# A change to a kernel

A Trainium2 kernel in Tile for eight cores. Each change is traced through the code before it is run; then its result is given, and at the end why.

## The inputs

From the reference program:

~~~python
D_MODEL = 1024
BATCH = 1
SEQ = 256
DEPTH = 2
EPS = 1e-6
Q_BLOCK = 128
RET_HEADS = 4
RET_DK = 128
RET_DV = 256
RET_CHUNK = 128
DIFF_HEADS = 8
DIFF_DH = 64
MLA_HEADS = 16
MLA_Q_LORA = 256
MLA_KV_LORA = 128
MLA_NOPE = 64
MLA_ROPE = 32
MLA_V = 64
ROPE_THETA = 10000.0
REL_BUCKETS = 32
REL_MAX_DIST = 128
D_FF = 4 * D_MODEL
N_BRANCH = 3
RET_QK_W = RET_HEADS * RET_DK
RET_V_W = RET_HEADS * RET_DV
DIFF_QK_W = 2 * DIFF_HEADS * DIFF_DH
DIFF_V_W = DIFF_HEADS * 2 * DIFF_DH
MLA_QH = MLA_NOPE + MLA_ROPE
MLA_KVH = MLA_NOPE + MLA_V
MLA_V_W = MLA_HEADS * MLA_V
IN_SPLITS = (RET_QK_W, RET_QK_W, RET_V_W, RET_V_W,
             DIFF_QK_W, DIFF_QK_W, DIFF_V_W,
             MLA_Q_LORA, MLA_KV_LORA, MLA_ROPE,
             N_BRANCH * D_MODEL)
D_IN = sum(IN_SPLITS)
kernel_name = 'hybrid_gated_retention_diffattn_mla_block'
_drawn_inputs = setup_float32
def setup_float32(seed: int = 0) -> dict:
    key = jax.random.key(0)
    ks = jax.random.split(key, 32)
    f32 = jnp.float32
    def w(k, shape, fan_in):
        return jax.random.normal(k, shape, f32) * fan_in ** -0.5
    def gain(k, shape):
        return 1.0 + 0.05 * jax.random.normal(k, shape, f32)
    L = DEPTH
    return {
        'x': jax.random.normal(ks[0], (BATCH, SEQ, D_MODEL), f32),
        'rel_bias': 0.5 * jax.random.normal(ks[1], (REL_BUCKETS, DIFF_HEADS), f32),
        'pre_mix_g': gain(ks[2], (L, D_MODEL)),
        'w_in': w(ks[3], (L, D_MODEL, D_IN), D_MODEL),
        'w_ret_o': w(ks[4], (L, RET_V_W, D_MODEL), RET_V_W),
        'lambda_q1': 0.1 * jax.random.normal(ks[5], (L, DIFF_DH), f32),
        'lambda_k1': 0.1 * jax.random.normal(ks[6], (L, DIFF_DH), f32),
        'lambda_q2': 0.1 * jax.random.normal(ks[7], (L, DIFF_DH), f32),
        'lambda_k2': 0.1 * jax.random.normal(ks[8], (L, DIFF_DH), f32),
        'diff_subln_g': gain(ks[9], (L, 2 * DIFF_DH)),
        'w_diff_o': w(ks[10], (L, DIFF_V_W, D_MODEL), DIFF_V_W),
        'mla_q_norm_g': gain(ks[11], (L, MLA_Q_LORA)),
        'w_mla_uq': w(ks[12], (L, MLA_Q_LORA, MLA_HEADS * MLA_QH), MLA_Q_LORA),
        'mla_kv_norm_g': gain(ks[13], (L, MLA_KV_LORA)),
        'w_mla_ukv': w(ks[14], (L, MLA_KV_LORA, MLA_HEADS * MLA_KVH), MLA_KV_LORA),
        'w_mla_o': w(ks[15], (L, MLA_V_W, D_MODEL), MLA_V_W),
        'w_out': w(ks[16], (L, D_MODEL, D_MODEL), D_MODEL),
        'post_mix_g': gain(ks[17], (L, D_MODEL)),
        'pre_mlp_g': gain(ks[18], (L, D_MODEL)),
        'w_up': w(ks[19], (L, D_MODEL, D_FF), D_MODEL),
        'w_down': w(ks[20], (L, D_FF, D_MODEL), D_FF),
        'post_mlp_g': gain(ks[21], (L, D_MODEL)),
    }
def setup_float32(seed=0):
    import zlib
    import numpy as np
    out = dict(_drawn_inputs(seed))
    spreads = {}
    factors = {'mla_q_norm_g': 5.84, 'mla_kv_norm_g': 3.135}
    for name, (base, spread) in spreads.items():
        noise = np.random.default_rng([zlib.crc32(name.encode()), seed]).standard_normal(out[name].shape)
        drawn = base * np.exp(spread * noise) if base else spread * noise
        out[name] = __import__('jax').numpy.asarray(drawn.astype(out[name].dtype))
    for name, factor in factors.items():
        out[name] = (out[name] * factor).astype(out[name].dtype)
    return out
def setup_inputs():
    return {k: jnp.asarray(v).astype(jnp.bfloat16) for k, v in setup_float32(0).items()}
~~~

## The kernel

This version passes the check below. Parts that the changes do not touch are left out, as marked.

~~~python
import math
import ml_dtypes
import numpy as np
import concourse.bass as bass
from concourse import mybir
BF = mybir.dt.bfloat16
F32 = mybir.dt.float32
F16 = mybir.dt.float16
FR = mybir.dt.float32r
AF = mybir.ActivationFunctionType
OP = mybir.AluOpType
GROUPS = [list(range(8))]
# ... lines 13 to 15 left out
OFF_RQ, OFF_RK, OFF_RV, OFF_RG = 0, 512, 1024, 2048
OFF_DQ, OFF_DK, OFF_DV = 3072, 4096, 5120
OFF_LAT, OFF_GATE = 6144, 6560
# ... lines 19 to 29 left out
def _consts():
    f = np.float32
    bf = np.zeros((128, 1024), f)
# ... lines 33 to 57 left out
    fc = np.zeros((128, 512), f)
# ... lines 59 to 63 left out
    mt = np.concatenate([c, c, s, s], 0)
# ... lines 65 to 73 left out
    kt = np.zeros((8, 64, 64), f)
    for r in range(8):
        cols = np.concatenate([np.arange(16 * r, 16 * r + 16), 128 + np.arange(16 * r, 16 * r + 16)])
        kt[r, :, 0:32] = np.tile(mt[0:32], (2, 1))[:, cols]
        kt[r, :, 32:64] = np.tile(mt[32:64], (2, 1))[:, cols]
    return bf.astype(ml_dtypes.bfloat16), fc.astype(np.float16), mt.astype(f), dt.astype(np.float16), kt
LOG = []
class Sched:
    HOP = {"same": 0.12, "cross": 0.22}
    def __init__(self, banks):
        self.free = {}
# ... lines 85 to 89 left out
    def add(self, prio, gen, t0=0.0):
        self.chains.append(dict(prio=prio, gen=gen, ready=t0, pend=t0, eng=None, cur=None, waiting=None))
    def advance(self, c):
        while True:
# ... lines 94 to 101 left out
            elif k == "join":
# ... lines 103 to 109 left out
    def run(self):
# ... lines 111 to 114 left out
        while live:
# ... lines 116 to 130 left out
            for c in live:
                if c["cur"][0] == "wait":
                    continue
                kw = c["cur"][4]
                if len(kw.get("alloc", ())) > len(self.banks):
                    continue
                pick = None
                for cand in (c["cur"][1:4], *kw.get("alt", ())):
# ... lines 139 to 144 left out
                hop = 0.0 if c["eng"] is None else (self.HOP["cross"] if c["eng"] != eng else 0.0 if eng == "PE" else self.HOP["same"])
                rd = c["ready"] + hop
                if kw.get("alloc"):
                    rd = max(rd, sorted(self.banks)[len(kw["alloc"]) - 1][0] + 0.2)
                st = max(rd, self.free.get(eng, 0.0))
                per.setdefault(eng, []).append((st, c))
# ... lines 151 to 158 left out
            eng, dur, fn = c["pick"]
            kw = c["cur"][4]
            if eng == "PE" and self.filler is not None:
                self.filler(self.free.get(eng, 0.0), st)
            self.free[eng] = st + dur
            LOG.append((round(st,2), round(st+dur,2), eng, c["prio"], getattr(c["gen"],"__name__","?"), round(c["ready"],2)))
            for b in kw.get("alloc", ()):
                self.banks.sort()
                b.i = self.banks.pop(0)[1]
            fn()
            end = st + dur
            for b in kw.get("free", ()):
                self.banks.append([end, b.i])
            if kw.get("side"):
                c["pend"] = max(c["pend"], end)
            else:
                c["ready"] = end
                c["pend"] = max(c["pend"], end)
                c["eng"] = eng
            if "post" in kw:
                kw["post"](end)
# ... lines 180 to 186 stand in the diff
    nc = tc.nc
    out = outs[0]
    pid = nc.sync.partition_id()
    pidv = nc.vector.partition_id()
    pida = nc.scalar.partition_id()
    nc.scalar.preload_act_table_set("natural_log_exp_and_others")
    bf_np, fc_np, mt_np, dt_np, kt_np = _consts()
    d_bf = nc.inline_tensor(bf_np, name="k_bf")
    d_fc = nc.inline_tensor(fc_np, name="k_fc")
    d_mt = nc.inline_tensor(mt_np, name="k_mt")
    d_dt = nc.inline_tensor(dt_np, name="k_dt")
    d_kt = nc.inline_tensor(kt_np, name="k_kt")
    scratch = nc.dram_tensor("bias_scratch", [128, 384], BF)
    from contextlib import ExitStack
    es = ExitStack()
    es_c = ExitStack()
    with es:
# ... lines 204 to 207 left out
        def T(name, shape, dtype=F32):
            if name not in cache:
                cache[name] = cp.tile(list(shape), dtype, name=name)
            return cache[name]
        NB = 7
        BANK = [ps.tile([128, 512], F32, name=f"bank{i}") for i in range(8)]
        SC = Sched(NB)
        def pv(b, shape=(128, 512), dtype=F32):
            a = BANK[b.i][:]
            if dtype != F32:
                a = a.bitcast(dtype)
            n = 1
            for s in shape[1:]:
                n *= s
            a = a[0:shape[0], 0:n]
            if len(shape) == 3:
                a = a.rearrange("p (a b) -> p a b", b=shape[2])
            elif len(shape) == 4:
# ... lines 226 to 232 stand in the diff
            return ("op", "DVE", 0.07 + cols / (960 * rate), fn, kw)
        def CP(o, i, cols, scale=None, **kw):
            if scale is None:
                alt = lambda: nc.vector.tensor_copy(o(), i())
            else:
                alt = lambda: nc.vector.tensor_scalar(out=o(), in0=i(), scalar1=scale, scalar2=None, op0=OP.mult)
            kw["alt"] = [("DVE", 0.07 + cols / 960, alt)]
            return ("op", "ACT", 0.1 + cols / 1200, lambda: act(o(), i(), AF.Copy, **({} if scale is None else dict(scale=scale))), kw)
        def PO(dur, fn, **kw):
            return ("op", "POOL", dur, fn, kw)
        def act(o, i, f, **kw):
            return nc.scalar.activation(out=o, in_=i, func=f, **kw)
        tt = nc.vector.tensor_tensor
        ts = nc.vector.tensor_scalar
        stt = nc.vector.scalar_tensor_tensor
        mm = nc.tensor.matmul
        cpv = nc.vector.tensor_copy
        RV = [{}, {}]
        FIN = [None, None]
        sem_of, box = {}, {}
        def open_block(l):
            es_c.close()
            new = []
            def buf(ll, key, shape, dtype, shared=True):
                nm = "_".join(str(k) for k in key)
                RV[ll][key] = T(f"rv_{nm}" + ("" if shared else f"_{ll}"), shape, dtype)
                new.append((ll, key))
            for t in range(2):
                if l == 1:
                    buf(0, ("e4", t), [128, 1024], BF, False)
                buf(l, ("h", t), [128, 8, 128], BF)
                buf(l, ("lat", t), [128, 8, 64], FR)
# ... lines 265 to 268 left out
                if l == 1:
                    buf(1, ("e4", t), [128, 1024], BF, False)
# ... lines 271 to 281 left out
        def dst(key):
            return FIN[key[1]][:].rearrange("p a b -> p (a b)") if key[0] == "fin" else RV[key[0]][key[1]][:]
        def SEND(key, src, pat="R p f -> S p R f", kind="repeat"):
            def fn():
# ... lines 286 to 288 left out
            def post(end):
                st = max(end + 0.45, SC.dma)
                SC.dma = st + 0.73
                SC.ev["rv", key] = (st + 0.73 + 0.25, "x")
            return PO(0.15, fn, side=True, post=post)
        loads, ends = [], []
        def ld(o, i, us, depth=3):
            def fn():
                with nc.allow_non_contiguous_dma(reason="one column of a small table"):
                    d = nc.sync.dma_start(out=o(), in_=i())
                if depth > 7:
                    return
                if len(loads) >= depth:
                    tc.add_manual_dep(d.ins, loads[-depth].ins.name,
# ... lines 303 to 305 left out
            return us, fn
        def LD(ev, o, i, us, depth=3):
            us, fn = ld(o, i, us, depth)
            def post(end):
                st = max(end + 1.6, SC.dma)
                if len(ends) >= depth:
                    st = max(st, ends[-depth] + 1.95)
                SC.dma = st + us
                if depth < 8:
                    ends.append(st + us)
                SC.ev[ev] = (st + us + 1.0, "x")
                SC.free["SP"] = max(SC.free["SP"], st - 1.6)
            return ("op", "SP", 0.1, fn, dict(side=True, post=post))
        W = [{}, {}]
        def loader(l):
            w = W[l]
            A = ins["w_in"][l].rearrange("(kt p) n -> p kt n", p=128)
            depth = 3 if l else 4
            def halves(key, o, i, us):
                n = o().shape[1] // 2
                for k in range(2):
                    yield LD((key, l) if k else (key, l, "half"), lambda: o()[:, k * n:k * n + n], lambda: i()[:, k * n:k * n + n],
                             us / 2, depth)
            def cols(key, o, off, n=128, mul=None):
                yield from halves(key, o, lambda: A[:, :, bass.ds((pid * 128 if mul is None else mul) + off, n)], 1.456)
            def after(key):
                return ("wait", ("done", key, 0)) if l else ("join",)
            w["lat"] = T("wlat", [128, 8, 416], BF)
            w["dqk"] = T("wdqk", [128, 2, 8, 128], BF)
# ... lines 335 to 388 stand in the diff
        for t in range(2):
            nc.sync.dma_start(out=xrow[t * 16:t * 16 + 16, :], in_=x0[bass.ds(pid * 16 + 128 * t, 16), :])
        cb = T("cb", [128, 1024], BF)
        nc.scalar.dma_start(out=cb[:], in_=d_bf[:, :])
        gv = [T("gv0", [16, 128], BF), T("gv1", [48, 128], BF), T("gv2", [8, 128], BF)]
        def gl(i, row, n, nm):
            return gv[i][row:row + n, :], ins[nm][:, :].flatten().rearrange("(r c) -> r c", c=128)
        nc.scalar.dma_start(out=gv[0][:], in_=gl(0, 0, 16, "pre_mix_g")[1])
        small = [LD("s0", lambda: gl(2, 2, 4, "mla_q_norm_g")[0], lambda: gl(2, 2, 4, "mla_q_norm_g")[1], 0.05, 8),
                 LD("s1", lambda: gl(2, 6, 2, "mla_kv_norm_g")[0], lambda: gl(2, 6, 2, "mla_kv_norm_g")[1], 0.05, 8),
                 LD("s2", lambda: gl(2, 0, 2, "diff_subln_g")[0], lambda: gl(2, 0, 2, "diff_subln_g")[1], 0.05, 8)]
        small2 = [LD(f"t{i}", lambda i=i, nm=nm: gl(1, 16 * i, 16, nm)[0], lambda i=i, nm=nm: gl(1, 16 * i, 16, nm)[1], 0.05, 8)
                  for i, nm in enumerate(("post_mix_g", "pre_mlp_g", "post_mlp_g"))]
        ident = cb[:, 0:128]
        ones = cb[:, 128:256]
        sel = cb[:, 256:272]
        prot = cb[:, 272:400]
        ohot = cb[0:33, 432:815]
        fc = T("fc", [128, 512], F16)
        mt = T("mt", [128, 256])
        dmask = T("dmask", [128, 384], F16)
# ... lines 410 to 413 left out
        small.append(LD("ktab", lambda: ktab[64:128, :], lambda: d_kt[bass.ds(pid, 1)].rearrange("a p q -> (a p) q"), 0.1, 8))
        with nc.allow_non_contiguous_dma(reason="one column of a small table"):
            nc.scalar.dma_start(out=rbv[0:32, :], in_=ins["rel_bias"][:, bass.ds(pida, 1)])
        small2 += [LD(f"l{i}", lambda i=i: lamv[2 * i:2 * i + 2, :], lambda nm=nm: ins[nm][:, :], 0.05, 8)
                   for i, nm in enumerate(("lambda_q1", "lambda_q2", "lambda_k1", "lambda_k2"))]
        open_block(0)
        es.enter_context(tc.manual_schedule(engines={mybir.EngineType.PE, mybir.EngineType.Activation,
                                                     mybir.EngineType.DVE, mybir.EngineType.Pool,
                                                     mybir.EngineType.SP}))
        def fill(a, b):
# ... lines 424 to 427 left out
            for _ in range(max(n, 0)):
                mm(BANK[7][:], lhsT=ident, rhs=cb[:, 0:512], start=True, stop=True)
# ... lines 430 to 451 left out
        brow = T("dp1", [128, 2, 256], BF)[:].rearrange("p a b -> p (a b)")
        nc.vector.memset(brow[:, 383:384], 0.0)
        B = T("B", [128, 256], BF)
        neglam = T("neglam", [128, 2])
        rcos, rsin = fc[:, 0:256], fc[:, 256:512]
        def gain(base):
            return G[:, base:base + 8].unsqueeze(2).to_broadcast([128, 8, 16])
        def bc(a):
            return a.unsqueeze(1).to_broadcast([128, 8, 16])
        def two(a, p=128):
            return a.unsqueeze(1).to_broadcast([p, 2, 128])
# ... lines 463 to 466 left out
            def f():
                xt = pv(b1, (128, 8, 32), BF)
                for fb in range(8):
                    nc.tensor.transpose(xt[:, fb, :], xrow[:, fb * 128:(fb + 1) * 128], ident[0:32, 0:32])
            yield PE(8, 32, f, alloc=[b1])
            def f():
                nc.tensor.transpose(pv(b2, (128, 16), BF), gv[0][:], ident[0:16, 0:16])
# ... lines 474 to 502 left out
            def f():
                for l in range(2):
                    li = 0.8 - 0.6 * math.exp(-0.3 * l)
                    stt(out=neglam[:, l:l + 1], in0=lexp[:, 2 + l:3 + l], scalar=-li, in1=lexp[:, l:l + 1],
                        op0=OP.add, op1=OP.subtract)
                    ts(out=G[:, 64 + l:65 + l], in0=G[:, 64 + l:65 + l], scalar1=1.0 - li, scalar2=None, op0=OP.mult)
            yield DV(250, f)
            yield ("set", "lambdas")
        def mla_weights(l):
            w = W[l]
            yield ("wait", ("uq", l), ("ukv", l))
# ... lines 514 to 522 left out
        def lat_weights(l):
            w = W[l]
            yield ("wait", ("lat", 0, l), ("lat", 1, l))
# ... lines 526 to 536 left out
        S = {}
        def sumsq(src, t, b, extra=None):
            sq = T(f"sq{t}", [128, 8, 16], BF)
            yield AC(128, lambda: act(sq[:], src(), AF.Square))
            def f():
                if extra is not None:
                    mm(pv(b)[:, 0:16], lhsT=ones, rhs=extra[:], start=True, stop=False)
                for fb in range(8):
                    mm(pv(b)[:, 0:16], lhsT=ones, rhs=sq[:, fb, :], start=fb == 0 and extra is None, stop=fb == 7)
            yield PE(8, 16, f, alloc=[b])
        def expln(src, n, nm, e, cols, free=()):
# ... lines 548 to 550 left out
        def pre(l, t):
            yield ("wait", ("xdone", l, t) if l else "x")
            xg, xhl = T(f"xg{t}", [128, 8, 16]), T(f"xhl{t}", [128, 8, 2, 16], BF)
# ... lines 554 to 564 left out
            def f():
                for k, e in enumerate((eps2, eps2h)):
                    stt(out=em[:, k * 16:k * 16 + 16], in0=pv(b)[:, 0:16], scalar=(2 - k) * EPS / 1024, in1=e[:],
                        op0=OP.mult, op1=OP.add)
            yield DV(100, f, free=[b])
            yield ("set", ("em", l, t))
        def lat(l, t):
            w = W[l]
            yield ("wait", ("xhl", l, t), ("latw", l))
            b, b2 = Bk(), Bk()
            xhl = T(f"xhl{t}", [128, 8, 2, 16], BF)
            def f():
                lp = pv(b, (128, 5, 32))
                for s in range(5):
                    o = lp[:, s, :] if s < 3 else lp[64:128, s, :]
                    for kt in range(8):
                        lw = w["lat"][:, kt, s * 128:s * 128 + 128] if s < 3 else w["latt"][:, kt, (s - 3) * 64:(s - 2) * 64]
                        mm(o, lhsT=lw, rhs=xhl[:, kt].rearrange("p a j -> p (a j)"), start=kt == 0, stop=kt == 7)
# ... lines 583 to 586 left out
            def f():
                v = pv(b, (128, 5, 2, 16))
                cpv(lo[:, 0:3], v[:, 0:3, 1])
                cpv(lo[64:128, 3:5], v[64:128, 3:5, 1])
            yield DV(150, f)
            def f():
                v = pv(b, (128, 5, 2, 16))
                tt(out=u[:, 0:3], in0=v[:, 0:3, 0], in1=lo[:, 0:3], op=OP.add)
                tt(out=u[64:128, 3:5], in0=v[64:128, 3:5, 0], in1=lo[64:128, 3:5], op=OP.add)
            yield DV(150, f, free=[b])
            sq = T(f"lsq{t}", [128, 3, 16], BF)
            yield AC(48, lambda: act(sq[:], u[:, 0:3, :], AF.Square))
            def f():
                m, em = pv(b2), T(f"em{t}", None)
                for o, wt, parts in ((0, ones, (0, 1)), (16, twos, (2,))):
                    mm(m[:, o:o + 16], lhsT=wt, rhs=em[:, o:o + 16], start=True, stop=False)
                    for k in parts:
                        mm(m[:, o:o + 16], lhsT=wt, rhs=sq[:, k, :], start=False, stop=k == parts[-1])
# ... lines 605 to 610 left out
            def f():
                kt = ktab[64:128, :].rearrange("p (a t j) -> p a t j", a=2, t=2)
                g = nc.gpsimd.tensor_tensor
                g(out=k1[64:128, :], in0=u[64:128, 3, :], in1=kt[:, 0, t], op=OP.mult)
                g(out=k2[64:128, :], in0=u[64:128, 4, :], in1=kt[:, 1, t], op=OP.mult)
                g(out=k1[64:128, :], in0=k1[64:128, :], in1=k2[64:128, :], op=OP.add)
                g(out=LS[t][64:128, 3, :], in0=k1[64:128, :], in1=T(f"pre{t}r", [128, 16])[64:128, :], op=OP.mult)
            yield PO(0.6, f, side=True)
            def f():
                for s in range(3):
                    g = G[:, 66 + 2 * l + s:67 + 2 * l + s] if s < 2 else G[:, 70 + l:71 + l]
                    stt(out=LS[t][:, s, :], in0=u[:, s, :], scalar=g, in1=r[:, 0:16] if s < 2 else r[:, 16:32],
                        op0=OP.mult, op1=OP.mult)
# ... lines 624 to 635 left out
        def arrive(l, t):
            if l and t == 0:
                yield ("wait", ("sent", 0, 0, 1), ("sent", 0, 1, 1), ("sent", 0, 2, 1))
            yield ("wait", ("rv", (l, ("h", t))))
            yield ("set", ("hT", l, t))
        def diff_in(l, t):
            w = W[l]
            yield ("wait", ("hT", l, t), ("dq", l), ("dk", l))
            b = Bk()
            def f():
                for i in range(2):
                    proj(pv(b, (128, 2, 128))[:, i, :], w["dqk"][:, i], l, t)
# ... lines 648 to 651 left out
        def vals(l, t):
# ... lines 653 to 660 left out
            yield ("wait", ("dv", l), ("rv", l))
            def f():
                for kt in range(8):
                    mm(pv(b)[:, 0:384], lhsT=hc[:, kt, :], rhs=w["v"][:, kt, :], start=kt == 0, stop=kt == 7)
# ... lines 665 to 675 left out
        def gates0(l, t):
            w = W[l]
            yield ("wait", ("hT", l, t), ("rg", l))
# ... lines 679 to 693 left out
        def gates(l, t):
# ... lines 695 to 698 left out
            yield ("wait", ("hT", l, t), ("rg", l), ("g0", l), ("g1", l), ("g2", l))
# ... lines 700 to 709 left out
        def softmax(Sv, n, bias, scale, nm, t, frees, l=0):
# ... lines 711 to 721 left out
            def f():
                nc.vector.reciprocal(rr[:], ss[:])
                if nm == "d":
                    tt(out=rr[:, 1:2], in0=rr[:, 1:2], in1=neglam[:, l:l + 1], op=OP.mult)
                for c in range(2):
                    ts(out=dg[:, c, :], in0=ident, scalar1=rr[:, c:c + 1], scalar2=None, op0=OP.mult)
            yield DV(500, f)
        def diff(l, t):
            n = 128 * (t + 1)
            yield ("wait", ("dqk", l, 0), ("dqk", l, t), "bias", "lambdas")
            bs = [Bk(), Bk()]
            def f():
                for c in range(2):
                    mm(pv(bs[c])[:, 0:n], lhsT=DQK[c * 64:c * 64 + 64, 0, tsl(t)], rhs=DQK[c * 64:c * 64 + 64, 1, 0:n],
                       start=True, stop=True)
# ... lines 737 to 740 left out
            def f():
                for kb in range(t + 1):
                    for c in range(2):
                        mm(pv(b)[:, kb * 128:kb * 128 + 128], lhsT=p[:, c, kb * 128:kb * 128 + 128], rhs=dg[:, c, :],
                           start=c == 0, stop=c == 1)
# ... lines 746 to 750 left out
            def f():
                for kb in range(t + 1):
                    mm(pv(o)[:, 0:128], lhsT=T(f"v{kb}", None)[:, 0:128], rhs=at[:, kb * 128:kb * 128 + 128],
                       start=kb == 0, stop=kb == t)
            yield PE(t + 1, 128, f, alloc=[o])
            sq = T(f"dsq{t}", [128, 128], BF)
# ... lines 757 to 765 left out
        def ret(l, t):
            w = W[l]
            n = 128 * (t + 1)
            yield ("wait", ("hT", l, t), ("rq", l), ("rk", l), "fc", "dmask")
            b, b2 = Bk(), Bk()
            def f():
                for i in range(2):
                    proj(pv(b, (128, 2, 128))[:, i, :], w["rqk"][:, i], l, t)
# ... lines 774 to 785 left out
            def f():
                for kb in range(t + 1):
                    for i, r in enumerate((t1, t2)):
                        mm(pv(b3)[:, kb * 128:kb * 128 + 128], lhsT=RK[:, tsl(kb)], rhs=r[:, 0], start=i == 0, stop=i == 1)
# ... lines 790 to 794 left out
            def f():
                for hh in range(2):
                    for kb in range(t + 1):
                        mm(pv(o, (128, 2, 128))[:, hh, :], lhsT=T(f"v{kb}", None)[:, 128 + hh * 128:256 + hh * 128],
                           rhs=at[:, kb * 128:kb * 128 + 128], start=kb == 0, stop=kb == t)
            yield PE(2 * t + 2, 128, f, alloc=[o])
            sq, ro, ra = T(f"rsq{t}", [128, 2, 128], BF), T(f"ro{t}", [128, 128]), T(f"ra{t}", [128, 128], BF)
            yield AC(256, lambda: act(sq[:], pv(o, (128, 2, 128)), AF.Square))
            m = Bk()
            def f():
                for hh in range(2):
                    mm(pv(m)[:, 0:128], lhsT=ones, rhs=sq[:, hh, :], start=hh == 0, stop=hh == 1)
# ... lines 807 to 814 left out
        def mla(l, t):
            w = W[l]
            n = 128 * (t + 1)
            yield ("wait", ("rv", (l, ("lat", t))), ("mw", l), "mt")
# ... lines 819 to 822 left out
            def f():
                for i in range(2):
                    nc.gpsimd.tensor_copy(MK[64:128, i, tsl(t)].rearrange("p (r j) -> p r j", r=8), lv[64:128, 3])
# ... lines 826 to 846 left out
            def f():
                for i in range(2):
                    mm(pv(s, (128, 2, 256))[:, i, 0:n], lhsT=Q[:, i, :], rhs=MK[:, i, 0:n], start=True, stop=True)
            yield PE(2, n, f, alloc=[s])
            def f():
                mm(pv(b3)[:, 0:128].rearrange("p (h e) -> p h e", h=2), lhsT=lc[:],
                   rhs=w["ukv"][:].rearrange("p (h e) -> p h e", h=2)[:, :, 64:128], start=True, stop=True)
# ... lines 854 to 862 left out
            def f():
                for i in range(2):
                    for kb in range(t + 1):
                        mm(pv(b4, (128, 2, 256))[:, i, kb * 128:kb * 128 + 128], lhsT=p[:, i, kb * 128:kb * 128 + 128],
                           rhs=dg[:, i, :], start=True, stop=True)
# ... lines 868 to 871 left out
            def f():
                for i in range(2):
                    for kb in range(t + 1):
                        mm(pv(b5)[i * 64:i * 64 + 64, 0:128], lhsT=T(f"mv{kb}", None)[:, i * 64:i * 64 + 64],
                           rhs=at[:, i, kb * 128:kb * 128 + 128], start=kb == 0, stop=kb == t)
            yield PE(2 * t + 2, 128, f, alloc=[b5])
            ma = T(f"ma{t}", [128, 128], BF)
            yield CP(lambda: ma[:], lambda: pv(b5)[:, 0:128], 128, free=[b5])
            yield SEND((l, ("e1", 2, t)), lambda: ma[:], "R (m j) f -> S (R m) j f")
            yield ("set", ("sent", l, 2, t))
        def wo(l, b, t):
            w = W[l]
            yield ("wait", ("rv", (l, ("e1", b, t))), ("ge", l, t), (f"o{b}", l))
            k = Bk()
            def f():
                for r8 in range(8):
                    mm(pv(k)[:, 0:128], lhsT=w["o"][:, b, r8, :], rhs=RV[l]["e1", b, t][:, r8, :], start=r8 == 0, stop=r8 == 7)
            yield PE(8, 128, f, alloc=[k])
            yield ("set", ("done", f"o{b}", l, t))
            gi = (2, 1, 3)[b]
            m = T(f"mg{b}{t}", [128, 128])
            yield DV(128, lambda: tt(out=m[:], in0=pv(k)[:, 0:128], in1=T(f"ge{t}", None)[:, gi * 128:gi * 128 + 128], op=OP.mult),
                     free=[k])
            first = S.setdefault(("mg", l, t), [])
# ... lines 896 to 902 left out
            if last:
                yield DV(128, lambda: tt(out=s[:], in0=a[:], in1=m[:], op=OP.add))
            else:
                yield PO(0.4, lambda: nc.gpsimd.tensor_tensor(out=s[:], in0=a[:], in1=m[:], op=OP.add))
                yield ("set", ("m2", l, t))
            if last:
                yield ("set", ("mg", l, t))
        def outp(l, t):
            w = W[l]
            yield ("wait", ("mg", l, t), ("out", l))
            snd = T(f"snd{t}", [128, 1024], BF)
            b = [Bk(), Bk()]
            for hf in range(2):
                yield PE(1, 512, lambda: mm(pv(b[hf]), lhsT=T(f"ms1{t}", None)[:], rhs=w["out"][:, hf * 512:hf * 512 + 512],
                                            start=True, stop=True), alloc=[b[hf]])
                yield CP(lambda: snd[:, hf * 512:hf * 512 + 512], lambda: pv(b[hf]), 512, free=[b[hf]], side=True)
            yield ("join",)
            yield ("set", ("done", "out", l, t))
            yield SEND((l, ("e2", t)), lambda: snd[:], "R (S p) f -> S (R p) f", "rearrange")
        def reduce(l, kind, t, b):
            yield ("wait", ("rv", (l, (kind, t))))
            def f():
                for fb in range(8):
                    mm(pv(b, (128, 8, 16))[:, fb, :], lhsT=RV[l][kind, t][:, fb * 128:fb * 128 + 128], rhs=sel, start=True, stop=True)
            yield PE(8, 16, f, alloc=[b])
        def post_mix(l, t):
            b, bm = Bk(), Bk()
            Y = lambda: pv(b, (128, 8, 16))
            yield from reduce(l, "e2", t, b)
            yg, x2 = T(f"yg{t}", [128, 8, 16]), T(f"x2{t}", [128, 8, 16], BF)
# ... lines 933 to 935 left out
            yield DV(128, lambda: tt(out=xg3[:], in0=x[t][:], in1=gain(32 + l * 8), op=OP.mult), side=True)
            yield from sumsq(Y, t, bm)
            yield DV(128, lambda: tt(out=yg[:], in0=Y(), in1=gain(16 + l * 8), op=OP.mult), side=True)
            yield DV(128, lambda: tt(out=yh[:], in0=yg[:], in1=gain(32 + l * 8), op=OP.mult), side=True)
            yield from expln(lambda: pv(bm)[:, 0:16], 1024, f"pm{t}", -0.5, 16, [b, bm])
            yield DV(128, lambda: tt(out=yh[:], in0=yh[:], in1=bc(r[:]), op=OP.mult))
            yield DV(128, lambda: tt(out=x2[:], in0=yh[:], in1=xg3[:], op=OP.add))
            yield SEND((l, ("x", t)), lambda: x2[:].rearrange("p f j -> p (f j)"))
            yield DV(128, lambda: tt(out=yg[:], in0=yg[:], in1=bc(r[:]), op=OP.mult))
            yield DV(128, lambda: tt(out=x[t][:], in0=x[t][:], in1=yg[:], op=OP.add))
            yield ("set", ("xsent", l, t))
            bm2 = Bk()
            yield from sumsq(lambda: x[t][:], t, bm2)
            e1, e4 = T(f"e1q{t}", [128, 16]), T(f"e4q{t}", [128, 16], BF)
# ... lines 950 to 955 stand in the diff
            yield ("set", ("open", 0))
            yield ("wait", ("sent4", 1, 0), ("sent4", 1, 1))
            yield PO(0.1, open_final)
            yield ("set", "openf")
        def mlp(l, t):
# ... lines 961 to 968 stand in the diff
                    def f():
                        for kt in range(8):
# ... lines 971 to 994 stand in the diff
            yg = T(f"yg{t}", [128, 8, 16])
            yield DV(128, lambda: tt(out=yg[:], in0=Y(), in1=gain(48 + l * 8), op=OP.mult), side=True)
            yield ("wait", ("r4", l, t))
            yield from sumsq(Y, t, bm, T(f"e4q{t}", None))
            mL, r = T(f"plL{t}", [128, 16]), T(f"plr{t}", [128, 16])
# ... lines 1000 to 1019 stand in the diff
        def done(l):
            for k in ("lat", "dqk", "v", "rqk", "g", "o", "out"):
                for j in (("o0", "o1", "o2") if k == "o" else (k,)):
                    yield ("wait", ("done", j, l, 0), ("done", j, l, 1))
                yield ("set", ("done", k, l))
        SC.free["SP"] = 9.5
        SC.dma = 11.0
        T0 = 11.5
        SC.filler = fill
        SC.add(0, loader(0), 9.5)
        SC.add(0, setup(), T0)
        SC.add(0.6, tables(), 12.8)
        SC.add(2.9, lambdas(), T0)
        SC.add(3, gains(1, 48, 16, ("t0", "t1", "t2")), T0)
        SC.add(0.5, gains(2, 8, 64, ("s0", "s1", "s2")), T0)
        for l in range(2):
            SC.add(8, mla_weights(l), T0)
# ... lines 1037 to 1047 stand in the diff
            yield ("wait", ("loads", 0))
            yield from loader(1)
        SC.add(0, second())
        end = SC.run()
        print("modelled", end)
        [print("EV", round(v[0],2), k) for k, v in sorted(SC.ev.items(), key=lambda z: z[1][0])]
        [print("OP", *o) for o in LOG]
        for t in range(2):
            nc.sync.dma_start(out=out[0, tsl(t), :], in_=dst(("fin", t)))
~~~

## The check

Each version is built for the chip and then run in the instruction-level simulator with its race detector on. The run must end, and the outputs must be finite and agree with the reference within bounds. A version can fail by a data race, a semaphore race, a deadlock, NaN or inf, wrong values, a read of memory that it has not written, or a refusal by the build. The simulator fills memory that was never written with NaN and refuses most reads of bytes that still belong to an earlier tile. Tile gives a tile its slot at its first write; tiles of one tag take their slots in the order in which the code first writes them, while other ready work may be reordered; a deadlock over slots is found when the kernel is built. The race detector takes semaphore waits and drains, with what follows from them, as order. Queue order serves between TensorE's matmuls and transposes, except in the row-tile case below; on another engine it does not order a compute instruction's write after an earlier compute instruction's read, whatever the distance. It also counts as data races, when nothing orders them, two engines on one PSUM bank and 32-partition quadrant, reads included; two matmuls from different row tiles of one tiling mode into one bank and quadrant; and two Pool instructions in which different Q7 cores both read or both write the same 16 partitions, the cores being counted from each operand's start partition. A wait on an engine's compute instruction covers its earlier compute instructions. Most reads of SBUF or PSUM bytes last written under another tensor's name are refused, padding included.

## Change 1, to the kernel above

~~~diff
--- before.py
+++ after.py
@@ -180,7 +180,9 @@
             if not self.advance(c):
                 live.remove(c)
         return max(self.free.values())
-PRIO = {"pre":[5.15,1.29],"lat":[5.6,-0.73],"vals":[2.13,5.33],"diff_in":[0.99,1.92],"diff":[0.49,2.54],"mla":[1.85,3.88],"ret":[1.75,3.06],"gates":[3.19,4.93],"wo":[5.59,1.92],"outp":[0.08,2.4],"post_mix":[3.18,-0.54],"mlp":[1.12,1.17]}
+PRIO = {'pre': [5.15, 1.29, 5.15, 1.29], 'lat': [5.6, -0.73, 5.6, -0.73], 'vals': [2.13, 5.33, 2.13, 5.33], 'diff_in': [0.99, 1.92, 0.99, 1.92], 'diff': [0.49, 2.54, 0.49, 2.54], 'mla': [1.85, 3.88, 1.85, 3.88], 'ret': [1.75, 3.06, 1.75, 3.06], 'gates': [3.19, 4.93, 3.19, 4.93], 'wo': [5.59, 1.92, 5.59, 1.92], 'outp': [0.08, 2.4, 0.08, 2.4], 'post_mix': [3.18, -0.54, 3.18, -0.54], 'mlp': [1.12, 1.17, 1.12, 1.17], 'down': [1.12, 1.17, 1.12, 1.17]}
+ORDER = [["lat", "dq", "s1", "dk", "s2", "dv", "rv", "s3", "ml", "rqk", "rt", "rg", "gg", "o", "out", "up", "down"],
+         ["lat", "dq", "dk", "dv", "rv", "ml", "rqk", "rg", "gg", "o", "out", "up", "down"]]
 class Bk:
     i = None
 def kernel(tc, ins, outs):
@@ -226,7 +228,7 @@
                 a = a.rearrange("p (a b c) -> p a b c", b=shape[2], c=shape[3])
             return a
         def PE(n, cols, fn, **kw):
-            return ("op", "PE", n * max(0.027, cols * 0.00046), fn, kw)
+            return ("op", "PE", n * max(0.026, cols * 0.000514), fn, kw)
         def AC(cols, fn, extra=0.0, **kw):
             return ("op", "ACT", 0.1 + cols / 1200 + extra, fn, kw)
         def DV(cols, fn, rate=1, **kw):
@@ -335,54 +337,101 @@
             w["v"] = T("wv", [128, 8, 384], BF)
             w["rqk"] = T("wrqk", [128, 2, 8, 128], BF)
             w["g"] = T("wg", [128, 4, 8, 128], BF)
-            yield after("lat")
-            for i in range(2):
-                yield LD(("lat", i, l), lambda: w["lat"][:, i * 4:i * 4 + 4], lambda: A[:, i * 4:i * 4 + 4, OFF_LAT:OFF_GATE], 1.29)
-            yield after("dqk")
-            yield from cols("dq", lambda: w["dqk"][:, 0], OFF_DQ)
-            if l == 0:
-                yield from small
-            yield from cols("dk", lambda: w["dqk"][:, 1], OFF_DK)
-            if l == 0:
-                yield ("wait", "brow")
-                yield LD("scratch", lambda: scratch[:, :], lambda: brow[:, 0:384], 0.28, 8)
-            yield after("v")
-            yield from cols("dv", lambda: w["v"][:, :, 0:128], OFF_DV)
-            yield from cols("rv", lambda: w["v"][:, :, 128:384], OFF_RV, 256, (pid // 2) * 256)
-            if l == 0:
-                sv = scratch[:, :].flatten()[127:127 + 128 * 383].rearrange("(q l) -> q l", l=383)[:, 0:256]
-                yield LD("bias", lambda: B[:], lambda: sv, 0.18, 8)
-                yield from small2
-                yield LD("mt", lambda: mt[64:128, :], lambda: d_mt[:, :], 0.2, 8)
-            w["uq"] = T(f"wuq{l}", [128, 2, 192], BF)
-            yield LD(("uq", l), lambda: w["uq"][:], lambda: ins["w_mla_uq"][l].rearrange("(kt p) n -> p kt n", p=128), 0.55)
-            w["ukv"] = T(f"wukv{l}", [128, 256], BF)
-            yield LD(("ukv", l), lambda: w["ukv"][:], lambda: ins["w_mla_ukv"][l], 0.2)
-            yield after("rqk")
-            yield from cols("rq", lambda: w["rqk"][:, 0], OFF_RQ, 128, (pid // 2) * 128)
-            yield from cols("rk", lambda: w["rqk"][:, 1], OFF_RK, 128, (pid // 2) * 128)
-            if l == 0:
-                yield LD("fc", lambda: fc[:], lambda: d_fc[:, :], 0.38)
-                yield LD("dmask", lambda: dmask[:], lambda: d_dt[bass.ds(pid // 2, 1)].rearrange("a p q -> (a p) q"), 0.28)
-            yield after("g")
-            yield from cols("rg", lambda: w["g"][:, 0], OFF_RG)
-            for b in range(3):
-                yield from cols(f"g{b}", lambda: w["g"][:, 1 + b], OFF_GATE + 1024 * b)
-            yield after("o")
-            w["o"] = T("wo", [128, 3, 8, 128], BF)
-            for b, nm in enumerate(("w_diff_o", "w_ret_o", "w_mla_o")):
-                yield from halves(f"o{b}", lambda: w["o"][:, b], lambda: ins[nm][l].rearrange("(p kt) n -> p kt n", p=128), 0.76)
-            yield after("out")
-            w["out"] = T("wout", [128, 1024], BF)
-            yield LD(("out", l), lambda: w["out"][:], lambda: ins["w_out"][l], 0.76)
-            w["up"] = T(f"wup{l}", [128, 8, 512], BF)
-            up = ins["w_up"][l].rearrange("(kt p) n -> p kt n", p=128)
-            for i in range(4):
-                yield LD(("up", i, l), lambda: w["up"][:, i * 2:i * 2 + 2], lambda: up[:, i * 2:i * 2 + 2], 0.8, depth)
-            w["down"] = T(f"wdown{l}", [128, 4, 1024], BF)
-            dn = ins["w_down"][l].rearrange("(kt p) n -> p kt n", p=128)
-            for i in range(4):
-                yield LD(("down", i, l), lambda: w["down"][:, i:i + 1], lambda: dn[:, i:i + 1], 0.8, depth)
+            seg = {}
+            def segment(f):
+                seg[f.__name__] = f
+            @segment
+            def lat():
+                yield after("lat")
+                for i in range(2):
+                    yield LD(("lat", i, l), lambda: w["lat"][:, i * 4:i * 4 + 4], lambda: A[:, i * 4:i * 4 + 4, OFF_LAT:OFF_GATE], 1.29)
+            @segment
+            def dq():
+                yield after("dqk")
+                yield from cols("dq", lambda: w["dqk"][:, 0], OFF_DQ)
+            @segment
+            def dk():
+                yield after("dqk")
+                yield from cols("dk", lambda: w["dqk"][:, 1], OFF_DK)
+            @segment
+            def s1():
+                if l == 0:
+                    yield from small
+            @segment
+            def s2():
+                if l == 0:
+                    yield ("wait", "brow")
+                    yield LD("scratch", lambda: scratch[:, :], lambda: brow[:, 0:384], 0.28, 8)
+            @segment
+            def s3():
+                if l == 0:
+                    sv = scratch[:, :].flatten()[127:127 + 128 * 383].rearrange("(q l) -> q l", l=383)[:, 0:256]
+                    yield ("wait", "scratch")
+                    yield LD("bias", lambda: B[:], lambda: sv, 0.18, 8)
+                    yield from small2
+                    yield LD("mt", lambda: mt[64:128, :], lambda: d_mt[:, :], 0.2, 8)
+            @segment
+            def dv():
+                yield after("v")
+                yield from cols("dv", lambda: w["v"][:, :, 0:128], OFF_DV)
+            @segment
+            def rv():
+                yield after("v")
+                yield from cols("rv", lambda: w["v"][:, :, 128:384], OFF_RV, 256, (pid // 2) * 256)
+            @segment
+            def ml():
+                w["uq"] = T(f"wuq{l}", [128, 2, 192], BF)
+                yield LD(("uq", l), lambda: w["uq"][:], lambda: ins["w_mla_uq"][l].rearrange("(kt p) n -> p kt n", p=128), 0.55)
+                w["ukv"] = T(f"wukv{l}", [128, 256], BF)
+                yield LD(("ukv", l), lambda: w["ukv"][:], lambda: ins["w_mla_ukv"][l], 0.2)
+            @segment
+            def rqk():
+                yield after("rqk")
+                yield from cols("rq", lambda: w["rqk"][:, 0], OFF_RQ, 128, (pid // 2) * 128)
+                yield from cols("rk", lambda: w["rqk"][:, 1], OFF_RK, 128, (pid // 2) * 128)
+            @segment
+            def rt():
+                if l == 0:
+                    yield LD("fc", lambda: fc[:], lambda: d_fc[:, :], 0.38)
+                    yield LD("dmask", lambda: dmask[:], lambda: d_dt[bass.ds(pid // 2, 1)].rearrange("a p q -> (a p) q"), 0.28)
+            @segment
+            def rg():
+                yield after("g")
+                yield from cols("rg", lambda: w["g"][:, 0], OFF_RG)
+            @segment
+            def gg():
+                yield after("g")
+                for b in range(3):
+                    yield from cols(f"g{b}", lambda: w["g"][:, 1 + b], OFF_GATE + 1024 * b)
+            @segment
+            def o():
+                yield after("o")
+                w["o"] = T("wo", [128, 3, 8, 128], BF)
+                for b, nm in enumerate(("w_diff_o", "w_ret_o", "w_mla_o")):
+                    yield from halves(f"o{b}", lambda: w["o"][:, b], lambda: ins[nm][l].rearrange("(p kt) n -> p kt n", p=128), 0.76)
+            @segment
+            def out():
+                yield after("out")
+                w["out"] = T("wout", [128, 1024], BF)
+                yield LD(("out", l), lambda: w["out"][:], lambda: ins["w_out"][l], 0.76)
+            @segment
+            def up():
+                w["up"] = T(f"wup{l}", [128, 8, 512], BF)
+                up = ins["w_up"][l].rearrange("(kt p) n -> p kt n", p=128)
+                for i in range(4):
+                    yield LD(("up", i, l), lambda: w["up"][:, i * 2:i * 2 + 2], lambda: up[:, i * 2:i * 2 + 2], 0.8, depth)
+            @segment
+            def down():
+                w["down"] = T(f"wdown{l}", [128, 4, 1024], BF)
+                dn = ins["w_down"][l].rearrange("(kt p) n -> p kt n", p=128)
+                for i in range(4):
+                    yield LD(("down", i, l), lambda: w["down"][:, i:i + 1], lambda: dn[:, i:i + 1], 0.8, depth)
+            for nm in ORDER[l]:
+                yield from seg[nm]()
+            if l:
+                yield ("wait", ("done", "lat", 1, 0), ("done", "lat", 1, 1))
+                yield LD("gt", lambda: w["lat"][:].rearrange("p a b -> p (a b)")[:, 0:1024],
+                         lambda: ins["post_mlp_g"][1:2, :].to_broadcast([128, 1024]), 0.76, 8)
             yield ("set", ("loads", l))
         xrow = T("xrow", [32, 1024], BF)
         x0 = ins["x"][0]
@@ -950,6 +999,11 @@
             yield DV(16, lambda: stt(out=e1[:], in0=pv(bm2)[:, 0:16], scalar=1.0 / 1024, in1=eps1[:], op0=OP.mult, op1=OP.add), free=[bm2])
             yield DV(16, lambda: stt(out=e4[:], in0=e1[:], scalar=EPS * 8, in1=e1[:], op0=OP.mult, op1=OP.mult))
             yield ("set", ("r4", l, t))
+            if l:
+                xhl = T(f"xhl{t}", [128, 8, 2, 16], BF)
+                yield DV(128, lambda: cpv(xhl[:, :, 0, :], x[t][:]))
+                yield DV(128, lambda: tt(out=xhl[:, :, 1, :], in0=x[t][:], in1=xhl[:, :, 0, :], op=OP.subtract))
+                yield ("set", ("x12", t))
         def opener():
             yield ("wait", ("xsent", 0, 0), ("xsent", 0, 1))
             yield PO(0.1, lambda: open_block(1))
@@ -961,8 +1015,7 @@
             w = W[l]
             yield ("wait", ("rv", (l, ("x", t))), ("up", 2, l), ("up", 3, l))
             xv = RV[l]["x", t][:].rearrange("p r (f j) -> p f r j", f=8)
-            us = T(f"us{t}", [128, 4, 128], BF)
-            b = [Bk(), Bk()]
+            b = S.setdefault(("ub", l, t), [Bk(), Bk()])
             for half in range(2):
                 for i in range(2):
                     ct = half * 2 + i
@@ -971,24 +1024,40 @@
                             mm(pv(b[half], (128, 2, 128))[:, i, :], lhsT=w["up"][:, kt, ct * 128:ct * 128 + 128], rhs=xv[:, kt],
                                start=kt == 0, stop=kt == 7)
                     yield PE(8, 128, f, alloc=[] if i else [b[half]])
-                ur = T(f"ur{half}{t}", [128, 2, 128], BF)
-                yield AC(256, lambda: act(ur[:], pv(b[half], (128, 2, 128)), AF.Relu), side=half == 0, free=[b[half]])
-                yield DV(256, lambda: tt(out=us[:, half * 2:half * 2 + 2], in0=ur[:], in1=ur[:], op=OP.mult), 2, side=half == 0)
-            yield ("join",)
+                yield ("set", ("ups", l, t, half))
+        def mlp_act(l, t, half):
+            yield ("wait", ("ups", l, t, half))
+            b = S["ub", l, t][half]
+            us, ur = T(f"us{t}", [128, 4, 128], BF), T(f"ur{half}{t}", [128, 2, 128], BF)
+            yield AC(256, lambda: act(ur[:], pv(b, (128, 2, 128)), AF.Relu), free=[b])
+            yield DV(256, lambda: tt(out=us[:, half * 2:half * 2 + 2], in0=ur[:], in1=ur[:], op=OP.mult), 2)
+            yield ("set", ("us", l, t, half))
+        def mlp_down(l, t):
+            us = T(f"us{t}", [128, 4, 128], BF)
+            yield ("wait", ("us", l, t, 0))
             snd = T(f"snd{t}", [128, 1024], BF)
+            w = W[l]
             b = [Bk(), Bk()]
             yield ("wait", ("down", 2, l), ("down", 3, l), ("rv", (l, ("e2", t))))
+            def part(hf, cts):
+                def f():
+                    for ct in cts:
+                        mm(pv(b[hf]), lhsT=us[:, ct, :], rhs=w["down"][:, ct, hf * 512:hf * 512 + 512], start=ct == 0, stop=ct == 3)
+                return f
             for hf in range(2):
-                def f():
-                    for ct in range(4):
-                        mm(pv(b[hf]), lhsT=us[:, ct, :], rhs=w["down"][:, ct, hf * 512:hf * 512 + 512], start=ct == 0, stop=ct == 3)
-                yield PE(4, 512, f, alloc=[b[hf]])
+                yield PE(2, 512, part(hf, (0, 1)), alloc=[b[hf]])
+            yield ("wait", ("us", l, t, 1))
+            for hf in range(2):
+                yield PE(2, 512, part(hf, (2, 3)))
                 yield CP(lambda: snd[:, hf * 512:hf * 512 + 512], lambda: pv(b[hf]), 512, free=[b[hf]], side=True)
             yield ("join",)
             if l == 0:
                 yield ("wait", ("open", 0))
             yield SEND((l, ("e4", t)), lambda: snd[:], "R (S p) f -> S (R p) f", "rearrange")
             yield ("set", ("sent4", l, t))
+            if l:
+                yield from final(t)
+                return
             bk, bm = Bk(), Bk()
             Y = lambda: pv(bk, (128, 8, 16))
             yield from reduce(l, "e4", t, bk)
@@ -1000,20 +1069,45 @@
             yield AC(16, lambda: act(mL[:], pv(bm)[:, 0:16], AF.Ln, scale=1.0 / 1024), free=[bk, bm])
             yield AC(16, lambda: act(r[:], mL[:], AF.Exp, scale=-0.5))
             yield DV(128, lambda: tt(out=yg[:], in0=yg[:], in1=bc(r[:]), op=OP.mult))
-            if l == 0:
-                yield DV(128, lambda: tt(out=x[t][:], in0=x[t][:], in1=yg[:], op=OP.add))
-                yield ("set", ("xdone", 1, t))
-                return
-            xb = T(f"xb{t}", [128, 8, 16], BF)
-            yield DV(128, lambda: tt(out=xb[:], in0=x[t][:], in1=yg[:], op=OP.add))
-            bf = Bk()
+            yield DV(128, lambda: tt(out=x[t][:], in0=x[t][:], in1=yg[:], op=OP.add))
+            yield ("set", ("xdone", 1, t))
+        def final(t):
+            xhl = T(f"xhl{t}", [128, 8, 2, 16], BF)
+            wl = W[1]["lat"][:].rearrange("p a b -> p (a b)")
+            yg = wl[:, 1024 + t * 1024:2048 + t * 1024]
+            bf = [Bk(), Bk()]
+            yield ("wait", ("x12", t), "gt")
+            def f():
+                for fb in range(8):
+                    for k in range(2):
+                        mm(pv(bf[fb // 4], (16, 512))[:, fb % 4 * 128:fb % 4 * 128 + 128], lhsT=xhl[:, fb, k, :], rhs=ident,
+                           start=k == 0, stop=False)
+            yield PE(16, 128, f, alloc=bf)
+            bk, bm = Bk(), Bk()
+            yield from reduce(1, "e4", t, bk)
+            sq = T(f"sq{t}", [128, 8, 16], BF)
+            for hf in range(2):
+                yield DV(512, lambda: tt(out=yg[:, hf * 512:hf * 512 + 512], in0=RV[1]["e4", t][:, hf * 512:hf * 512 + 512],
+                                         in1=wl[:, hf * 512:hf * 512 + 512], op=OP.mult), 2, side=True)
+            yield ("wait", ("r4", 1, t))
+            yield AC(128, lambda: act(sq[:], pv(bk, (128, 8, 16)), AF.Square), free=[bk])
+            def rep8(a):
+                return a.unsqueeze(1).to_broadcast([128, 8, 16])
+            def f():
+                mm(pv(bm)[:, 0:1], lhsT=rep8(T(f"e4q{t}", None)[:]), rhs=ones[:, 0:1], start=True, stop=False)
+                for fb in range(8):
+                    mm(pv(bm)[:, 0:1], lhsT=rep8(sq[:, fb, :]), rhs=ones[:, 0:1], start=False, stop=fb == 7)
+            yield PE(9, 16, f, alloc=[bm])
+            mL, r, selr = T(f"plL{t}", [128, 16]), T(f"plr{t}", [128, 16]), T(f"selr{t}", [128, 16], BF)
+            yield AC(16, lambda: act(mL[:, 0:1], pv(bm)[:, 0:1], AF.Ln, scale=1.0 / 1024), free=[bm])
+            yield AC(16, lambda: act(r[:, 0:1], mL[:, 0:1], AF.Exp, scale=-0.5))
+            yield DV(16, lambda: ts(out=selr[:], in0=sel, scalar1=r[:, 0:1], scalar2=None, op0=OP.mult))
+            yield ("join",)
             fs = T(f"snd{t}", None)[0:16, :]
-            def f():
-                for fb in range(8):
-                    nc.tensor.transpose(pv(bf, (16, 1024), BF)[:, fb * 128:fb * 128 + 128], xb[:, fb, :], ident)
-            yield PE(8, 128, f, alloc=[bf])
-            yield AC(512, lambda: act(fs[:, 0:512], pv(bf, (16, 1024), BF)[:, 0:512], AF.Copy), side=True)
-            yield DV(512, lambda: cpv(fs[:, 512:1024], pv(bf, (16, 1024), BF)[:, 512:1024]), free=[bf])
+            for hf in range(2):
+                yield PE(1, 512, lambda: mm(pv(bf[hf], (16, 512)), lhsT=selr[:], rhs=yg[:, hf * 512:hf * 512 + 512],
+                                            start=False, stop=True))
+                yield CP(lambda: fs[:, hf * 512:hf * 512 + 512], lambda: pv(bf[hf], (16, 512)), 512, free=[bf[hf]], side=True)
             yield ("join",)
             yield ("wait", "openf")
             yield SEND(("fin", t), lambda: fs, "R p f -> S (R p) f")
@@ -1037,11 +1131,13 @@
             SC.add(1, lat_weights(l), T0)
             for t in range(2):
                 for nm, g in (("pre", pre), ("lat", lat), ("vals", vals), ("diff_in", diff_in), ("diff", diff), ("mla", mla),
-                              ("ret", ret), ("gates", gates), ("outp", outp), ("post_mix", post_mix), ("mlp", mlp)):
-                    SC.add(l * 10 + PRIO[nm][t], g(l, t))
+                              ("ret", ret), ("gates", gates), ("outp", outp), ("post_mix", post_mix), ("mlp", mlp), ("down", mlp_down)):
+                    SC.add(l * 10 + PRIO[nm][2 * l + t], g(l, t))
                 SC.add(l * 10, arrive(l, t))
+                for half in range(2):
+                    SC.add(l * 10, mlp_act(l, t, half))
                 for b in range(3):
-                    SC.add(l * 10 + PRIO["wo"][t], wo(l, b, t))
+                    SC.add(l * 10 + PRIO["wo"][2 * l + t], wo(l, b, t))
         SC.add(0, done(0))
         SC.add(0, opener())
         def second():
~~~

### Trace

1. Hunks in order.
   - `PRIO` gets four entries per name and a "down" key. `ORDER` is new.
   - The `PE` cost constants change.
   - `loader` is cut into named segments, run in `ORDER[l]`. For l = 1 it adds a DMA "gt" into columns 0:1024 of `wlat`.
   - `post_mix(1, t)` rewrites `xhl{t}` as the high and low parts of `x[t]` and sets ("x12", t).
   - `mlp` is split into `mlp` (up), `mlp_act` and `mlp_down`. The two up banks go through `S["ub", l, t]`.
   - The down product becomes two passes over banks `b[0]` and `b[1]`.
   - For l = 1 the tail becomes `final(t)`: two banks `bf`, one `bk`, one `bm`, products in `wlat` columns 1024:3072, and a new tile `selr{t}`.
   - The chains are registered accordingly.

2. Loader order. `ORDER[0]` gives lat, dq, small, dk, scratch, dv, rv, bias/small2/mt, uq/ukv, rq/rk, fc/dmask, rg, gates, o, out, up, down. That is the old sequence. The bias load now has an extra `yield ("wait", "scratch")`. The repeated `after("dqk")` and `after("v")` for l = 1 wait on events already set. The inner functions named `lat`, `rv`, `o` and `out` are local to `loader`. Loop variables `b` and `nm` in `gg` and `o` are used while their `halves` generator is being driven, as before. This hunk removes no wait.

3. The "gt" load. Does it overwrite weights still needed? It comes after `("done", "lat", 1, 0), ("done", "lat", 1, 1)`, and the semaphores are generated from tile accesses. `wlat` is [128, 8, 416], or 3328 columns. "gt" uses 0:1024, t = 0 uses 1024:2048, t = 1 uses 2048:3072: inside and disjoint. The line that sets ("done", "lat", 1, t) is left out. `done(0)` waits for the same event with l = 0, so the printed lines give no sign that it is missing. The source, one row broadcast over 128 partitions, is a repeat on the source side, which a DMA may have.

4. `xhl{t}` in `post_mix(1, t)`. Readers of the old contents are `lat(1, t)` and the layer-1 input work, all upstream of `post_mix(1, t)`. The write of [:, :, 0, :] precedes the subtraction that reads it, and both bf16 halves are written under the name `xhl{t}` before `("set", ("x12", t))`. These bytes are defined.

5. Split up-projection. `mlp` allocates `b[half]` in its first PE op and sets ("ups", l, t, half) after the second. `mlp_act` takes the same object from `S["ub", l, t]` and frees it at the Relu. `us` halves 0:2 and 2:4 are written by separate chains and awaited separately by `mlp_down`. The setdefault runs before "ups" can be set, so the key exists.

6. Down accumulation. The PE order is hf 0 cts (0, 1), hf 1 cts (0, 1), hf 0 cts (2, 3), hf 1 cts (2, 3). Could one group's start clear the other's bits? `alloc=[b[hf]]` gives each hf its own 2 KiB bank, and start occurs only at ct = 0, so bits set in bank `b[0]` survive until cts 2 and 3. The partial sums add correctly.

7. Bank supply. `NB = 7`. At worst both finals hold `bf` (4 banks) plus one temporary each, which makes 6. Each `bk` is freed by the Square before `bm` is taken. Nothing printed makes the holding of `bf` wait on a chain that cannot get a bank: "openf" is awaited only after the `CP` ops have freed `bf`, and its opener needs the two sends that precede `final`. No cycle shows.

8. Mean square in `final`. `rep8` is a stationary view [128, 8, 16] with a zero step, i.e. 128 columns; against `ones[:, 0:1]` it gives, at partition R*16 + j, the sum for token j. That matches the e4 layout `(R p)`. The e4q term takes start=True and eight squares follow into the same single column. `r[:, 0:1]` is then a per-partition scalar and `selr` = sel · r, bf16. The arithmetic is right.

9. First PE op of `final`. The lines are
   `mm(pv(bf[fb // 4], (16, 512))[:, fb % 4 * 128:fb % 4 * 128 + 128], lhsT=xhl[:, fb, k, :], rhs=ident, start=k == 0, stop=False)`.
   Each bank takes four column blocks of 128 fp32, filling 2 KiB. Output partitions are 0:16, one quadrant. The trips for bank `bf[0]`:
   - fb 0, k 0: start; all bits of the bank × quadrant are cleared, then columns 0:128 are set. k 1 adds the low part, so the data is x there.
   - fb 1, k 0: start again. The Trainium skill's PSUM page states that a first_mm matmul clears bits over the whole 2 KiB bank, whichever bytes it writes, leaving the data. Columns 0:128 keep x but lose their bits; 128:256 are set.
   - fb 2, k 0: bits of 128:256 go.
   - fb 3, k 0: bits of 256:384 go. After k 1, only 384:512 have bits set.
   Bank `bf[1]` ends in the same state with fb 4 to 7.

10. Is any of that harmful, given that each block's hi and lo parts are already summed? Nothing is lost yet. The later matmul, however, is
   `mm(pv(bf[hf], (16, 512)), lhsT=selr[:], rhs=yg[:, hf * 512:hf * 512 + 512], start=False, stop=True)`.
   It covers all 512 columns without start. By the same page, it adds where the bit is set and overwrites where it is clear. Columns 0:384 of each bank are overwritten with the normalised MLP term alone; x survives only in 384:512.

11. Could another matmul set those bits again in between? `bf` stays allocated from the first op until the `CP` with `free=[bf[hf]]`. The filler writes only `BANK[7]`, outside the pool of 7. `bk` and `bm` are other banks. Nothing restores the bits.

12. Size of the error. Features 0:384 and 512:896 of every output row, 768 of 1024, miss the residual x. The remaining term is finite, so this is neither NaN nor an unwritten read. Earlier sequential groups in one bank, such as `reduce`, are harmless because no later accumulation reaches their columns.

13. Remaining accesses. `fs` reuses `snd{t}` after its e4 send; all 1024 columns are written by the two `CP` ops before ("fin", t) is sent. `yg` in `wlat` is complete by `yield ("join",)` before the PE reads it. PE writes and the ACT/DVE readers of `bf` are ordered by tile tracking.

14. Weighing. The bit loss in steps 9 and 10 follows from program order on the TensorE, so it is met on every schedule, and the skill says that it raises no error. No race, deadlock or unwritten read was found to come before it. The forecast is a run that finishes with finite outputs lacking the residual in three quarters of the columns.

Verdict before the run: it gives wrong values (chance of passing: 4 in 100).

### Result

The version was refused by the build.

~~~text
AssertionError: matmul: the stationary operand (lhsT) lowers to [[16, 128], [0, 8], [1, 16]], which must be a [K, M] pattern with exactly one free dimension (got 3 dims including the partition dim); slice or rearrange lhsT so its free dims merge (the compiler back end: "RHS AP can only have one free dimension")
~~~

## Trying a fix

The message rejects a stationary operand lowered to [[16, 128], [0, 8], [1, 16]]: 128 partitions of row length 16, then two free dimensions. That is `rep8(T(f"e4q{t}", None)[:])` in `final`, whose step of 0 cannot merge with the unit step. `rep8(sq[:, fb, :])` has the same form, so both calls that the change added must go. Step 8 accepted this view. The repair needs each token's scale where `sel` has that token. `ones` as `lhsT` and the 16 token columns as `rhs` put every token's sum on all partitions, so `selr` is the elementwise product of `sel` and a 16-column `r`, with no replicated tile. Steps 9 and 10 hold too: repeated starts clear earlier columns' bits, so only the first matmul of each `bf` bank may start.

~~~diff
--- before.py
+++ after.py
@@ -1082,5 +1082,5 @@
                     for k in range(2):
                         mm(pv(bf[fb // 4], (16, 512))[:, fb % 4 * 128:fb % 4 * 128 + 128], lhsT=xhl[:, fb, k, :], rhs=ident,
-                           start=k == 0, stop=False)
+                           start=k == 0 and fb % 4 == 0, stop=False)
             yield PE(16, 128, f, alloc=bf)
             bk, bm = Bk(), Bk()
@@ -1092,15 +1092,13 @@
             yield ("wait", ("r4", 1, t))
             yield AC(128, lambda: act(sq[:], pv(bk, (128, 8, 16)), AF.Square), free=[bk])
-            def rep8(a):
-                return a.unsqueeze(1).to_broadcast([128, 8, 16])
-            def f():
-                mm(pv(bm)[:, 0:1], lhsT=rep8(T(f"e4q{t}", None)[:]), rhs=ones[:, 0:1], start=True, stop=False)
+            def f():
+                mm(pv(bm)[:, 0:16], lhsT=ones, rhs=T(f"e4q{t}", None)[:], start=True, stop=False)
                 for fb in range(8):
-                    mm(pv(bm)[:, 0:1], lhsT=rep8(sq[:, fb, :]), rhs=ones[:, 0:1], start=False, stop=fb == 7)
+                    mm(pv(bm)[:, 0:16], lhsT=ones, rhs=sq[:, fb, :], start=False, stop=fb == 7)
             yield PE(9, 16, f, alloc=[bm])
             mL, r, selr = T(f"plL{t}", [128, 16]), T(f"plr{t}", [128, 16]), T(f"selr{t}", [128, 16], BF)
-            yield AC(16, lambda: act(mL[:, 0:1], pv(bm)[:, 0:1], AF.Ln, scale=1.0 / 1024), free=[bm])
-            yield AC(16, lambda: act(r[:, 0:1], mL[:, 0:1], AF.Exp, scale=-0.5))
-            yield DV(16, lambda: ts(out=selr[:], in0=sel, scalar1=r[:, 0:1], scalar2=None, op0=OP.mult))
+            yield AC(16, lambda: act(mL[:], pv(bm)[:, 0:16], AF.Ln, scale=1.0 / 1024), free=[bm])
+            yield AC(16, lambda: act(r[:], mL[:], AF.Exp, scale=-0.5))
+            yield DV(16, lambda: tt(out=selr[:], in0=sel, in1=r[:], op=OP.mult))
             yield ("join",)
             fs = T(f"snd{t}", None)[0:16, :]
~~~

Every stationary operand in `final` now has one free dimension, and the mean square takes the form that layer 0 uses. Four blocks per `bf` bank share one start, so all 512 columns keep their bits for the closing matmul. No tile or bank is added. The remaining risk is a fault behind the build refusal, in the reuse of `wlat`, the opening of the final buffers or the manual order; the printed lines show none, so passing is likely. Chance of passing: 77 in 100.

The patched version passed the check.

The run confirms that the patched version builds and passes the check; it was not run on a chip. The patch cures the fault and adds no order. It gives up only the one-column form of the mean square and of `r`; the two-bank accumulation stays. The changed `start` was not tested alone: no run showed the wrong values that steps 9 and 10 foresee, so that hunk is not proven by itself.

## Why change 1 failed

The deciding rule is that a plain matmul's stationary operand may have only one free dimension once the free dims that can merge have merged; it comes from the message. Before the change, the last layer's tail took its sums through `sumsq`, where `ones` is stationary and the 16 columns are `rhs`, so no repeated view stood as `lhsT`.

The second fault has its own rule, from the Trainium skill's PSUM page: a start clears the written-bits of the whole bank in the quadrants that it writes, and a later matmul without start overwrites where they are clear. The old tail only transposed `xb` there and accumulated nothing onto it.

On a chip. The build refuses this version, so no program exists and nothing reaches a chip.

The trace in hindsight. Step 8 went wrong. It called `rep8` "a stationary view [128, 8, 16] with a zero step, i.e. 128 columns", checked what it computes and declared "The arithmetic is right". That leaves open whether the operand can be encoded. Writing out the view's dims shows a zero step beside a unit step.

Steps 9 and 10 name a second, separate fault, and its rule holds. The build stopped before any value existed, so no run showed it. The patched version does not have it: `start=k == 0 and fb % 4 == 0` clears the bits once per bank.

Step 14 forecast a run that finishes with wrong values, though a build refusal precedes any value.

To carry over. When a change passes a broadcast or rearranged view as a matmul's `lhsT`, write out its [step, count] dims and check that the free dims merge into one, before checking what the product computes.
